# Completion semaphores for the double-buffered gate-table stores in the expert stage

A Trainium2 kernel in raw Bass, reviewed for correctness before it was run.

## The reference

~~~python
import math
import jax, jax.numpy as jnp
from jax import lax
import numpy as np
D_MODEL = 1024
BATCH = 1
SEQ = 512
DEPTH = 1
DEC_BATCH = 8
DEC_SEQ = 4
PAST_LEN = 2048
PAGE_SIZE = 128
N_META = 16
MLA_HEADS = 8
QK_NOPE = 64
QK_ROPE = 32
V_DIM = 64
Q_RANK = 256
KV_RANK = 128
ROPE_THETA = 10000.0
Q_BLOCK = 128
SM_SCALE = (QK_NOPE + QK_ROPE) ** -0.5
ML_HEADS = 4
ML_DH = 128
ML_W = ML_HEADS * ML_DH
CHUNK = 64
MLA_W = MLA_HEADS * V_DIM
MIX_W = MLA_W + ML_W
O_CQ = 0
O_CKV = O_CQ + Q_RANK
O_KR = O_CKV + KV_RANK
O_MQ = O_KR + QK_ROPE
O_MK = O_MQ + ML_W
O_MV = O_MK + ML_W
O_MO = O_MV + ML_W
O_G = O_MO + ML_W
IN_W = O_G + 2 * ML_HEADS
PEER_HEADS = 8
N_KEYS = 128
N_EXPERTS = N_KEYS * N_KEYS
PEER_DQ = 256
PEER_TOPK = 16
PEER_BLOCK = 256
DN_ALPHA = (2.0 * DEPTH) ** 0.25
DN_BETA = (8.0 * DEPTH) ** -0.25
EPS = 1e-5
kernel_name = "hymba_mla_mlstm_peer_step"
def layer_norm(x, g, b):
    xf = x.astype(jnp.float32)
    mu = xf.mean(-1, keepdims=True)
    var = jnp.square(xf - mu).mean(-1, keepdims=True)
    return ((xf - mu) * lax.rsqrt(var + EPS) * g + b).astype(x.dtype)
def rms_norm(x, g):
    xf = x.astype(jnp.float32)
    return (xf * lax.rsqrt(jnp.square(xf).mean(-1, keepdims=True) + 1e-6) * g).astype(x.dtype)
def rope(x, pos):
    half = QK_ROPE // 2
    inv = ROPE_THETA ** (-jnp.arange(half, dtype=jnp.float32) / half)
    ang = pos.astype(jnp.float32)[:, None] * inv
    ang = ang.reshape((ang.shape[0],) + (1,) * (x.ndim - 3) + (half,))
    cos, sin = jnp.cos(ang), jnp.sin(ang)
    xf = x.astype(jnp.float32)
    x1, x2 = xf[..., :half], xf[..., half:]
    return jnp.concatenate([x1 * cos - x2 * sin, x1 * sin + x2 * cos], axis=-1).astype(x.dtype)
def mixer_project(h, pos, w_in, b_gates, q_norm_g, w_qb, kv_norm_g, w_kvb):
    B, T, _ = h.shape
    z = jnp.einsum('btd,de->bte', h, w_in)
    c_q = z[..., O_CQ:O_CKV]
    c_kv = z[..., O_CKV:O_KR]
    k_r = z[..., O_KR:O_MQ]
    q = jnp.einsum('btr,re->bte', rms_norm(c_q, q_norm_g), w_qb).reshape(B, T, MLA_HEADS, QK_NOPE + QK_ROPE)
    q_nope, q_rope = q[..., :QK_NOPE], rope(q[..., QK_NOPE:], pos)
    w_uk = w_kvb.reshape(KV_RANK, MLA_HEADS, QK_NOPE + V_DIM)[..., :QK_NOPE]
    q_lat = jnp.einsum('bthd,chd->bthc', q_nope, w_uk)
    ckv = rms_norm(c_kv, kv_norm_g)
    kpe = rope(k_r, pos)
    mq = z[..., O_MQ:O_MK].reshape(B, T, ML_HEADS, ML_DH)
    mk = z[..., O_MK:O_MV].reshape(B, T, ML_HEADS, ML_DH) * (ML_DH ** -0.5)
    mv = z[..., O_MV:O_MO].reshape(B, T, ML_HEADS, ML_DH)
    og = jax.nn.sigmoid(z[..., O_MO:O_G])
    gates = z[..., O_G:].astype(jnp.float32) + b_gates.astype(jnp.float32)
    ig = gates[..., :ML_HEADS]
    lf = jax.nn.log_sigmoid(gates[..., ML_HEADS:])
    return q_lat, q_rope, ckv, kpe, mq, mk, mv, ig, lf, og
def mla_attend(q_lat, q_rope, q_pos, ckv, kpe, k_pos):
    s = jnp.einsum('bqhc,bkc->bhqk', q_lat, ckv) + jnp.einsum('bqhr,bkr->bhqk', q_rope, kpe)
    s = s.astype(jnp.float32) * SM_SCALE
    s = jnp.where(k_pos[None, :] <= q_pos[:, None], s, -jnp.inf)
    p = jax.nn.softmax(s, axis=-1).astype(ckv.dtype)
    return jnp.einsum('bhqk,bkc->bqhc', p, ckv)
def mla_prompt(q_lat, q_rope, ckv, kpe):
    B, T, H, C = q_lat.shape
    n_blk = -(-T // Q_BLOCK)
    pad = n_blk * Q_BLOCK - T
    qlb = jnp.pad(q_lat, ((0, 0), (0, pad), (0, 0), (0, 0))).reshape(B, n_blk, Q_BLOCK, H, C).transpose(1, 0, 2, 3, 4)
    qrb = jnp.pad(q_rope, ((0, 0), (0, pad), (0, 0), (0, 0))).reshape(B, n_blk, Q_BLOCK, H, QK_ROPE).transpose(1, 0, 2, 3, 4)
    pos_b = jnp.arange(n_blk * Q_BLOCK).reshape(n_blk, Q_BLOCK)
    k_pos = jnp.arange(T)
    out = lax.map(lambda a: mla_attend(a[0], a[1], a[2], ckv, kpe, k_pos), (qlb, qrb, pos_b))
    return out.transpose(1, 0, 2, 3, 4).reshape(B, n_blk * Q_BLOCK, H, C)[:, :T]
def mlstm_chunk(state, q, k, v, ig, lf):
    C0, n0, m0 = state
    q, k, v = (a.astype(jnp.float32) for a in (q, k, v))
    L = q.shape[1]
    b = jnp.cumsum(lf, axis=1).transpose(0, 2, 1)
    igh = ig.transpose(0, 2, 1)
    causal = jnp.tril(jnp.ones((L, L), dtype=bool))
    D = jnp.where(causal, b[..., :, None] - b[..., None, :] + igh[..., None, :], -jnp.inf)
    inter = b + m0[..., None]
    m = jnp.maximum(inter, D.max(-1))
    w = jnp.exp(D - m[..., None])
    a = jnp.exp(inter - m)
    wqk = w * jnp.einsum('blhd,bshd->bhls', q, k)
    num = a[..., None] * jnp.einsum('bhvk,blhk->bhlv', C0, q) + jnp.einsum('bhls,bshv->bhlv', wqk, v)
    den = a * jnp.einsum('bhk,blhk->bhl', n0, q) + wqk.sum(-1)
    h = num / jnp.maximum(jnp.abs(den), jnp.exp(-m))[..., None]
    bL = b[..., -1]
    dec = bL[..., None] - b + igh
    mL = jnp.maximum(bL + m0, dec.max(-1))
    ws = jnp.exp(dec - mL[..., None])
    aL = jnp.exp(bL + m0 - mL)
    CL = aL[..., None, None] * C0 + jnp.einsum('bhs,bshv,bshk->bhvk', ws, v, k)
    nL = aL[..., None] * n0 + jnp.einsum('bhs,bshk->bhk', ws, k)
    return (CL, nL, mL), h.transpose(0, 2, 1, 3)
def mlstm_prompt(q, k, v, ig, lf):
    B, T = q.shape[:2]
    f32 = jnp.float32
    state = (jnp.zeros((B, ML_HEADS, ML_DH, ML_DH), f32), jnp.zeros((B, ML_HEADS, ML_DH), f32),
             jnp.zeros((B, ML_HEADS), f32))
    state, h_meta = mlstm_chunk(state, q[:, :N_META], k[:, :N_META], v[:, :N_META], ig[:, :N_META], lf[:, :N_META])
    nc = (T - N_META) // CHUNK
    def split(a):
        a = a[:, N_META:]
        return a.reshape((B, nc, CHUNK) + a.shape[2:]).swapaxes(0, 1)
    state, h_rest = lax.scan(lambda s, xs: mlstm_chunk(s, *xs), state, tuple(split(a) for a in (q, k, v, ig, lf)))
    h_rest = h_rest.swapaxes(0, 1).reshape(B, nc * CHUNK, ML_HEADS, ML_DH)
    return state, jnp.concatenate([h_meta, h_rest], axis=1)
def mixer_output(o_lat, h_ml, og, w_kvb, mh_norm_g, w_o, dtype):
    B, T = o_lat.shape[:2]
    w_uv = w_kvb.reshape(KV_RANK, MLA_HEADS, QK_NOPE + V_DIM)[..., QK_NOPE:]
    o_mla = jnp.einsum('bthc,chv->bthv', o_lat, w_uv).reshape(B, T, MLA_W)
    mu = h_ml.mean(-1, keepdims=True)
    var = jnp.square(h_ml - mu).mean(-1, keepdims=True)
    hn = ((h_ml - mu) * lax.rsqrt(var + EPS)).reshape(B, T, ML_W)
    o_ml = (hn * mh_norm_g).astype(dtype) * og
    return jnp.einsum('bte,ed->btd', jnp.concatenate([o_mla.astype(dtype), o_ml], axis=-1), w_o)
def peer_block(x, w_pq, sub_keys, expert_u, expert_v):
    n = x.shape[0]
    q = jnp.einsum('nd,de->ne', x, w_pq).reshape(n, PEER_HEADS, 2, PEER_DQ // 2)
    s = jnp.einsum('nhpc,hpkc->nhpk', q, sub_keys).astype(jnp.float32)
    sv, si = lax.top_k(s, PEER_TOPK)
    cand = (sv[:, :, 0, :, None] + sv[:, :, 1, None, :]).reshape(n, PEER_HEADS, PEER_TOPK * PEER_TOPK)
    cv, ci = lax.top_k(cand, PEER_TOPK)
    e1 = jnp.take_along_axis(si[:, :, 0], ci // PEER_TOPK, axis=-1)
    e2 = jnp.take_along_axis(si[:, :, 1], ci % PEER_TOPK, axis=-1)
    experts = e1 * N_KEYS + e2
    g = jax.nn.softmax(cv, axis=-1)
    act = jax.nn.gelu(jnp.einsum('nhkd,nd->nhk', expert_u[experts], x).astype(jnp.float32))
    return jnp.einsum('nhk,nhkd->nd', (g * act).astype(x.dtype), expert_v[experts])
def peer(h, w_pq, sub_keys, expert_u, expert_v):
    shp = h.shape
    x = h.reshape(-1, D_MODEL)
    N = x.shape[0]
    nb = -(-N // PEER_BLOCK)
    xb = jnp.pad(x, ((0, nb * PEER_BLOCK - N), (0, 0))).reshape(nb, PEER_BLOCK, D_MODEL)
    out = lax.map(lambda xx: peer_block(xx, w_pq, sub_keys, expert_u, expert_v), xb)
    return out.reshape(-1, D_MODEL)[:N].reshape(shp)
def setup_inputs(seed: int = 0) -> dict:
    key = jax.random.key(seed)
    ks = jax.random.split(key, 32)
    nrm = jax.random.normal
    f32 = jnp.float32
    n_pages = PAST_LEN // PAGE_SIZE
    n_used = DEC_BATCH * n_pages
    n_pool = n_used + n_used // 4
    page_table = jax.random.permutation(ks[0], n_pool)[:n_used].reshape(DEC_BATCH, n_pages).astype(jnp.int32)
    def gain(k, shape):
        return 1.0 + 0.02 * nrm(k, shape, f32)
    b_gates = jnp.concatenate([0.1 * nrm(ks[1], (DEPTH, ML_HEADS), f32),
                               jnp.linspace(3.0, 6.0, ML_HEADS, dtype=f32)[None] + 0.1 * nrm(ks[2], (DEPTH, ML_HEADS), f32)], axis=-1)
    return {
        "x_prompt": nrm(ks[3], (BATCH, SEQ, D_MODEL), f32),
        "x_sample": nrm(ks[4], (DEC_BATCH, DEC_SEQ, D_MODEL), f32),
        "cache_ckv": nrm(ks[5], (DEPTH, n_pool, PAGE_SIZE, KV_RANK), f32),
        "cache_kpe": nrm(ks[6], (DEPTH, n_pool, PAGE_SIZE, QK_ROPE), f32),
        "page_table": page_table,
        "state_C": 0.1 * nrm(ks[7], (DEPTH, DEC_BATCH, ML_HEADS, ML_DH, ML_DH), f32),
        "state_n": 0.1 * nrm(ks[8], (DEPTH, DEC_BATCH, ML_HEADS, ML_DH), f32),
        "state_m": nrm(ks[9], (DEPTH, DEC_BATCH, ML_HEADS), f32),
        "meta_tokens": nrm(ks[10], (N_META, D_MODEL), f32),
        "ln_in_g": gain(ks[11], (D_MODEL,)),
        "ln_in_b": 0.02 * nrm(ks[12], (D_MODEL,), f32),
        "w_in": nrm(ks[13], (DEPTH, D_MODEL, IN_W), f32) * D_MODEL ** -0.5,
        "b_gates": b_gates,
        "q_norm_g": gain(ks[14], (DEPTH, Q_RANK)),
        "w_qb": nrm(ks[15], (DEPTH, Q_RANK, MLA_HEADS * (QK_NOPE + QK_ROPE)), f32) * Q_RANK ** -0.5,
        "kv_norm_g": gain(ks[16], (DEPTH, KV_RANK)),
        "w_kvb": nrm(ks[17], (DEPTH, KV_RANK, MLA_HEADS * (QK_NOPE + V_DIM)), f32) * KV_RANK ** -0.5,
        "mh_norm_g": gain(ks[18], (DEPTH, ML_W)),
        "w_o": nrm(ks[19], (DEPTH, MIX_W, D_MODEL), f32) * (MIX_W ** -0.5 * DN_BETA),
        "ln1_g": gain(ks[20], (DEPTH, D_MODEL)),
        "ln1_b": 0.02 * nrm(ks[21], (DEPTH, D_MODEL), f32),
        "w_pq": nrm(ks[22], (DEPTH, D_MODEL, PEER_HEADS * PEER_DQ), f32) * D_MODEL ** -0.5,
        "sub_keys": nrm(ks[23], (DEPTH, PEER_HEADS, 2, N_KEYS, PEER_DQ // 2), f32) * (PEER_DQ // 2) ** -0.5,
        "expert_u": nrm(ks[24], (DEPTH, N_EXPERTS, D_MODEL), f32) * D_MODEL ** -0.5,
        "expert_v": nrm(ks[25], (DEPTH, N_EXPERTS, D_MODEL), f32) * DN_BETA,
        "ln2_g": gain(ks[26], (DEPTH, D_MODEL)),
        "ln2_b": 0.02 * nrm(ks[27], (DEPTH, D_MODEL), f32),
    }
def reference(x_prompt, x_sample, cache_ckv, cache_kpe, page_table, state_C, state_n, state_m,
              meta_tokens, ln_in_g, ln_in_b, w_in, b_gates, q_norm_g, w_qb, kv_norm_g, w_kvb,
              mh_norm_g, w_o, ln1_g, ln1_b, w_pq, sub_keys, expert_u, expert_v, ln2_g, ln2_b):
    B = x_prompt.shape[0]
    DB, S = x_sample.shape[:2]
    dt = x_prompt.dtype
    meta = jnp.broadcast_to(meta_tokens[None].astype(dt), (B, N_META, D_MODEL))
    hp = layer_norm(jnp.concatenate([meta, x_prompt], axis=1), ln_in_g, ln_in_b)
    hs = layer_norm(x_sample, ln_in_g, ln_in_b)
    T = hp.shape[1]
    past_len = page_table.shape[1] * cache_ckv.shape[2]
    pos_p = jnp.arange(T)
    pos_s = past_len + jnp.arange(S)
    k_pos_s = jnp.arange(past_len + S)
    ckv_p_l, kpe_p_l, C_p_l, n_p_l, m_p_l = [], [], [], [], []
    ckv_s_l, kpe_s_l, C_s_l, n_s_l, m_s_l = [], [], [], [], []
    for l in range(DEPTH):
        q_lat, q_rope, ckv, kpe, mq, mk, mv, ig, lf, og = mixer_project(
            hp, pos_p, w_in[l], b_gates[l], q_norm_g[l], w_qb[l], kv_norm_g[l], w_kvb[l])
        o_lat = mla_prompt(q_lat, q_rope, ckv, kpe)
        (Cp, np_, mp), h_ml = mlstm_prompt(mq, mk, mv, ig, lf)
        a_p = mixer_output(o_lat, h_ml, og, w_kvb[l], mh_norm_g[l], w_o[l], dt)
        hp = layer_norm(DN_ALPHA * hp + a_p, ln1_g[l], ln1_b[l])
        hp = layer_norm(DN_ALPHA * hp + peer(hp, w_pq[l], sub_keys[l], expert_u[l], expert_v[l]), ln2_g[l], ln2_b[l])
        ckv_p_l.append(ckv); kpe_p_l.append(kpe)
        C_p_l.append(Cp.astype(dt)); n_p_l.append(np_.astype(dt)); m_p_l.append(mp.astype(dt))
        q_lat, q_rope, ckv, kpe, mq, mk, mv, ig, lf, og = mixer_project(
            hs, pos_s, w_in[l], b_gates[l], q_norm_g[l], w_qb[l], kv_norm_g[l], w_kvb[l])
        ckv_all = jnp.concatenate([cache_ckv[l][page_table].reshape(DB, past_len, KV_RANK).astype(ckv.dtype), ckv], axis=1)
        kpe_all = jnp.concatenate([cache_kpe[l][page_table].reshape(DB, past_len, QK_ROPE).astype(kpe.dtype), kpe], axis=1)
        o_lat = mla_attend(q_lat, q_rope, pos_s, ckv_all, kpe_all, k_pos_s)
        st = (state_C[l].astype(jnp.float32), state_n[l].astype(jnp.float32), state_m[l].astype(jnp.float32))
        (Cs, ns, ms), h_ml = mlstm_chunk(st, mq, mk, mv, ig, lf)
        a_s = mixer_output(o_lat, h_ml, og, w_kvb[l], mh_norm_g[l], w_o[l], dt)
        hs = layer_norm(DN_ALPHA * hs + a_s, ln1_g[l], ln1_b[l])
        hs = layer_norm(DN_ALPHA * hs + peer(hs, w_pq[l], sub_keys[l], expert_u[l], expert_v[l]), ln2_g[l], ln2_b[l])
        ckv_s_l.append(ckv); kpe_s_l.append(kpe)
        C_s_l.append(Cs.astype(dt)); n_s_l.append(ns.astype(dt)); m_s_l.append(ms.astype(dt))
    y_prompt = hp[:, N_META:]
    y_sample = hs
    return (y_prompt, y_sample,
            jnp.stack(ckv_p_l), jnp.stack(kpe_p_l), jnp.stack(C_p_l), jnp.stack(n_p_l), jnp.stack(m_p_l),
            jnp.stack(ckv_s_l), jnp.stack(kpe_s_l), jnp.stack(C_s_l), jnp.stack(n_s_l), jnp.stack(m_s_l))
_drawn_inputs = setup_inputs
def setup_inputs(seed=0):
    import zlib
    import numpy as np
    out = dict(_drawn_inputs(seed))
    spreads = {}
    factors = {'q_norm_g': 7.058, 'kv_norm_g': 2.749, 'mh_norm_g': 3.405, 'ln2_g': 2.788, 'ln2_b': 3.118}
    for name, (base, spread) in spreads.items():
        noise = np.random.default_rng([zlib.crc32(name.encode()), seed]).standard_normal(out[name].shape)
        drawn = base * np.exp(spread * noise) if base else spread * noise
        out[name] = __import__('jax').numpy.asarray(drawn.astype(out[name].dtype))
    for name, factor in factors.items():
        out[name] = (out[name] * factor).astype(out[name].dtype)
    return out
~~~

## The kernel before

This version failed with a semaphore race:

~~~text
SemaphoreRace: Activation (I-5835) waits for semaphore $219 gs >= 16, which can be met by SP (I-1133) (incremented it to 16) and also by SP (I-1135) (incremented it to 32): on hardware the wait may pass after either.
~~~

Parts that the change does not touch are left out, as marked.

~~~python
from contextlib import ExitStack
import concourse.bass as bass
from concourse import mybir
ALU = mybir.AluOpType
ACT = mybir.ActivationFunctionType
F32 = mybir.dt.float32
F32R = mybir.dt.float32r
I32 = mybir.dt.int32
U32 = mybir.dt.uint32
AX = mybir.AxisListType.X
D = 1024
KD = D // 128
NS = 32
SB, SS = 8, 4
NPR = 528
NT = NS + NPR
TR = 112
TI = NT // TR
ST = TI - 1
S0 = ST * TR
GW = (S0, TR)
G0 = (0, S0)
ND, TD = 3, 128
NG = S0 - ND * TD
NH, NOPE, ROPE, VD = 8, 64, 32, 64
MH, DH = 4, 128
QR, KVR = 256, 128
SM_SCALE = float((NOPE + ROPE) ** -0.5)
PAGES, PAGE = 16, 128
PH, NK, TOPK = 8, 128, 16
ALPHA = float(2.0 ** 0.25)
BIG = 1e30
SLOTS = PH * TOPK
RECORD = KVR + PAGE + ROPE
Z0W = QR + KVR + ROPE + 2 * MH
CONSTS = dict(ident=128, iota=128, ones=128, mask=TI * NT, ltd0=TR, ltdc=TR, lt01=TR, ltz=TR, smask=SB * NS, sellast=128,
              lsel=NS, selb=SB, lastb=SB, pmask=1, cos=TI * 16, sin=TI * 16)
VECS = dict(qg=QR, kvg=KVR, mhg=MH * DH, bg=2 * MH, m0=TI * MH)
# ... lines 39 to 44 left out
CO, C_END = offsets(CONSTS)
VO, V_END = offsets(VECS, C_END)
SMALL = V_END
NB = 4
RING = 6
HALF = TD // 2
NHALF = 2 * ND
XT0 = 5608
H0 = XT0 + KD * NT
TOP = 53000
def build(nc, x, consts, vecs, lnin, ln1, ln2, w_in, w_qb, w_uk, w_uv, w_o, w_pq, sub_keys,
          eu, ev, euv, cache, pages, ct0, nt0,
          o_y, o_ckv, o_kpe, o_c, o_n, o_m, o_cs, o_ns):
    with ExitStack() as ctx:
        ps = ctx.enter_context(nc.psum_tensor("ps", [128, 8, 512], F32))
        ptab = ctx.enter_context(nc.sbuf_tensor("ptab", [1, SB * PAGES], I32))
        def sem(name):
            return ctx.enter_context(nc.semaphore(name))
        gates = nc.dram_tensor("gates", [NHALF * NK, NK * HALF], F32, kind="Internal").ap()
        hrow = nc.dram_tensor("hrow", [S0, D], F32, kind="Internal").ap()
        whole = ExitStack()
        lo = whole.enter_context(nc.sbuf_tensor("lo", [128, H0], F32))
        hi = whole.enter_context(nc.sbuf_tensor("hi", [128, TOP - H0], F32))
# ... lines 68 to 121 left out
        LNV = H0 + TI * D
# ... lines 123 to 129 left out
        ZK = Z0 + TI * Z0W
# ... lines 131 to 135 left out
        WQB = 38256
# ... lines 137 to 141 left out
        QRT = Q0 + 4 * NT
        qrT = view(QRT, 2, NT)
        QRK = QRT + 2 * NT
        qrk = view(QRK, TI, NH * ROPE, rows=TR)
        QL = QRK + TI * NH * ROPE
# ... lines 147 to 150 left out
        WUK = 51876
        wuk, wuv = view(WUK, 4, 128), view(WUK + 512, NH * VD)
        CT = QRK + 1024
# ... lines 154 to 171 left out
        MK = CO["mask"][0]
        skT = view(MK, 16, NK)
        pqT = view(MK + 2048, 2, S0)
        WO = TT0
# ... lines 176 to 178 left out
        XM = LN1 + 2 * D
        xm = view(XM, KD, S0)
        PB = XM + KD * S0
        HP = PAGES // 2
        even = [view(at, HP, RECORD) for at in (PB, 46436, 38244)]
        odd = [view(at, HP, RECORD) for at in (33384, 35688, 40548)]
        WPQ = 38244
        wpq = [view(WPQ + p * 4096, KD, 512) for p in range(2)]
        assert PB + HP * RECORD <= 33384 and PB <= ZK + 2 * TI * 512 and WPQ + 8192 <= 46436
        SW = 48740
# ... lines 189 to 196 left out
        SC = TT0
        sc = view(SC, ND + 1, 16, NK)
        scb = view(LNV, 16, NK, rows=TR)
        TK = SC + (ND + 1) * 2048
# ... lines 201 to 213 left out
        ES = SC + 2 * 2048
        eq = view(ES, PH, TOPK, TOPK)
        cand = view(ES, 4, 256)
        tks = view(ES + 1024, 4, 256)
        SLOT_A, SLOT_B = H0, SC
        wob = [view(at, KD, 512) for at in (SLOT_A, SLOT_B)]
        xmb = view(ES, KD, TR)
        ln1b = [view(ES + KD * TR, D, rows=TR), view(3888, D, rows=TR)]
        assert ES + KD * TR + D <= ES + 2048 and CO["smask"][0] + SB * NS <= 3888 and 3888 + D <= V_END
        idxg, gvalg = view(3456, 64).bitcast(U32), view(3520, 64)
        idxs = view(3632, SLOTS, rows=TR).bitcast(U32)
        gval = view(3760, SLOTS, rows=TR)
        adot, ga, hk = (view(4912 + n * RING, RING) for n in range(3))
        OH = PB
        oh1 = [view(OH + n * 4 * NK, 4, NK) for n in range(3)]
        oh2 = [view(OH + (3 + n) * 4 * NK, 4, NK) for n in range(3)]
        oe2 = [view(OH + (6 + n) * 4 * NK, 4, NK) for n in range(2)]
        ohT = view(OH + 32 * NK, 3, TD)
        STG = 36004
        stage = [view(STG + p * NK * HALF, NK, HALF) for p in range(2)]
        assert OH + 32 * NK + 3 * TD <= STG and STG + 2 * NK * HALF <= 52388
        uraw = [view(MK + p * D, D) for p in range(2)]
        vb = [view(XT0 + n * D, D) for n in range(NB)]
        gt = [view(PB + p * NHALF * 2 * HALF, NHALF, 2 * HALF) for p in range(2)]
        hd = [view(PB + 4 * ND * TD + p * ND * TD, ND * TD) for p in range(2)]
        ab = view(PB + 6 * ND * TD, 2, ND * TD)
        assert PB + 8 * ND * TD <= STG
        ring = [view(STG + n * 2 * D, 2, D) for n in range(RING)]
        AC = STG + RING * 2 * D
        hidg = view(AC, D)
        acc = [view(AC + D + e * D, D) for e in range(2)]
        gsum = view(AC + 3 * D, D)
        lnv2 = view(ES, 2, D)
        yt = view(TK, ND, D)
        placed = [0]
        def rounded(name, at, *dims):
            if at > placed[0]:
                ctx.enter_context(nc.sbuf_tensor(f"before_{name}", [128, at - placed[0]], F32))
            n = 1
            for d in dims:
                n *= d
            placed[0] = at + n
            return ctx.enter_context(nc.sbuf_tensor(name, [128, *dims], F32R))
        uh0 = rounded("uh0", 2432, D)[:, :]
        uh = [uh0, rounded("uh1", 3888, D)[:, :]]
        xh = rounded("xh", SLOT_A, KD, ND * TD)[:, :, :]
        ul1 = rounded("ul1", SLOT_A + KD * ND * TD, D)[:, :]
        xl = rounded("xl", SLOT_B, KD, ND * TD)[:, :, :]
        ul = [rounded("ul0", SLOT_B + KD * ND * TD, D)[:, :], ul1]
        def as32(ap):
            return ap.bitcast(F32)
        s = {n: sem(n) for n in (
            "x0_in x_in ident_in consts_in ln_in w_in0 w_in1 uk_in ct_in dve_step act_step "
            "var_ready std_ready ln_done ht_ps ht_done z_ps z_done ssq_ready rms_std "
            "tok_done tt_ps tt_done q_ps q_done rot_done qrt_ps qrt_done qrc_ready qrs_ps qs_ready "
            "ls_abs ls_log lf_ready cum_ps dg_ready dg_ps csbc_done "
            "mla_s mla_max mla_exp mla_p mla_tps mla_pt mla_o mla_done "
            "inter_ps numt_done numi_ps inter_done ml_m ml_w ml_qk ml_p ml_tps ml_pt ml_num ml_h hvar hstd ml_gated "
            "mlast_ps ws_lin ws_exp wsp_done vw_ready cst_ps cst_done sel_ready sel_ps sws_lin sws_exp wsb_done "
            "vwb_ready sst_ps sst_done c_in0 c_in1 c_in2 d_in0 d_in1 d_in2 "
            "sm_kr sm_kt sm_kc sm_s sm_max sm_mt sm_dg sm_mb sm_sub sm_exp sm_o sm_done "
            "keep_done wo_in ln1_in row_out xm_ps xm_done wo_ps res_done pq_in0 pq_in1 pq_ps pq_done sc_ps sc_done l1_done "
            "tk_lin tk_exp tk_pick tr_ps tr_done oh1_done oe2_done oh2_done gm_ps ev_done gs "
            "u_in0 u_in1 v_in0 v_in1 v_in2 v_in3 g_in0 g_in1 r_in0 r_in1 r_in2 r_in3 r_in4 r_in5 "
            "s_ps a_done h_done y_ps uh_done ul_done xh_done xl_done dot_done gg_done hk_done acc_done ln2_in hg_in gsum_done pt_in "
            "out_tok out_c out_cs out_y").split()}
        w_in_sem, pq_in, u_in, g_in = ([a, b] for a, b in (
            (s["w_in0"], s["w_in1"]), (s["pq_in0"], s["pq_in1"]), (s["u_in0"], s["u_in1"]), (s["g_in0"], s["g_in1"])))
        v_in = [s[f"v_in{n}"] for n in range(4)]
        r_in = [s[f"r_in{n}"] for n in range(RING)]
        c_in, d_in = [s[f"c_in{n}"] for n in range(3)], [s[f"d_in{n}"] for n in range(3)]
        NJ = TI * NH
        def tile(i):
            return slice(i * TR, (i + 1) * TR)
        def group(n):
            return slice(G0[n], G0[n] + GW[n])
        def bc(ap, axis, n):
            return ap.unsqueeze(axis).broadcast_to(ap.shape[:axis] + [n] + ap.shape[axis:]) if isinstance(ap.shape, list) \
                else ap.unsqueeze(axis).broadcast_to(list(ap.shape[:axis]) + [n] + list(ap.shape[axis:]))
        block = ctx.enter_context(nc.Block())
        @block.sync
        def _(sp):
            sp.dma_start(hid[:, 0, :], x[0:TR, :]).then_inc(s["x0_in"], 16)
            sp.dma_start(lnv, lnin[0:TR]).then_inc(s["ln_in"], 16)
            sp.dma_start(ident, consts[:, 0:128]).then_inc(s["ident_in"], 16)
            sp.dma_start(hid[:, 1:TI, :], x[TR:NT, :].rearrange("(i p) d -> p i d", p=TR)).then_inc(s["x_in"], 16)
            for c in range(5):
                if c >= 2:
                    sp.wait_ge(s["z_ps"], TI * (c - 1))
                sp.dma_start(wring[:, c % 2], w_in[c]).then_inc(w_in_sem[c % 2], 16)
                if c == 0:
                    sp.dma_start(lo[:, 128:C_END], consts[:, 128:C_END]).then_inc(s["consts_in"], 16)
                    sp.dma_start(lo[:, C_END:V_END], vecs).then_inc(s["consts_in"], 16)
                    sp.dma_start(ptab[:, :], pages).then_inc(s["pt_in"], 16)
            sp.dma_start(wuk, w_uk).then_inc(s["uk_in"], 16)
            sp.dma_start(wuv, w_uv).then_inc(s["uk_in"], 16)
            sp.wait_ge(s["z_ps"], 4 * TI)
            sp.dma_start(wqb, w_qb).then_inc(s["uk_in"], 16)
            sp.wait_ge(s["tok_done"], 1)
            sp.dma_start(o_ckv.rearrange("(i p) c -> p i c", p=TR), z0[:, :, QR:QR + KVR]).then_inc(s["out_tok"], 16)
            sp.dma_start(o_kpe.rearrange("(i p) c -> p i c", p=TR),
                         z0[:, :, QR + KVR:QR + KVR + ROPE]).then_inc(s["out_tok"], 16)
            sp.wait_ge(s["qs_ready"], 1)
            sp.dma_start(nst, nt0).then_inc(s["ct_in"], 16)
            sp.wait_ge(s["mla_s"], NJ)
            sp.dma_start(ct, ct0).then_inc(s["ct_in"], 16)
            def load_pages(b):
                with sp.Fori(0, HP // 4) as kq:
                    for r in range(4):
                        page = sp.value_load(ptab[0:1, bass.ds(kq * 4 + (b * PAGES + r), 1)], min_val=0, max_val=cache.shape[0] - 1)
                        sp.dma_start(even[b % 3][:, bass.ds(kq * 4 + r, 1), :].rearrange("p a c -> p (a c)"),
                                     cache[bass.ds(page, 1)].rearrange("a k c -> (a k) c")).then_inc(c_in[b % 3], 16)
            def load_queries(m, p):
                sp.dma_start(wpq[p] if m < 4 else wob[p], w_pq[m % 4]).then_inc(pq_in[p], 16)
            sp.wait_ge(s["mla_tps"], NJ)
            load_queries(0, 0)
            sp.wait_ge(s["keep_done"], 1)
            sp.wait_ge(s["ml_qk"], TI * MH)
            sp.wait_ge(s["out_tok"], 32)
            sp.dma_start(wo, w_o).then_inc(s["wo_in"], 16)
            sp.wait_ge(s["cst_done"], 1)
            sp.dma_start(o_c, cst[:, 0:512]).then_inc(s["out_c"], 16)
            sp.dma_start(o_n, cst[:, 512:516]).then_inc(s["out_c"], 16)
            sp.dma_start(o_m.rearrange("(i p) h -> p i h", p=TR), mabs).then_inc(s["out_c"], 16)
            sp.wait_ge(s["sst_done"], SB + 1)
            sp.dma_start(o_cs, ct).then_inc(s["out_cs"], 16)
            sp.dma_start(o_ns, nst).then_inc(s["out_cs"], 16)
            sp.dma_start(ln1v, ln1[0:TR]).then_inc(s["ln1_in"], 16)
            sp.dma_start(skT, sub_keys).then_inc(s["ln1_in"], 16)
            sp.wait_ge(s["out_c"], 48)
            load_queries(1, 1)
            sp.wait_ge(s["pt_in"], 16)
            sp.wait_ge(s["xm_ps"], 8)
            load_pages(0)
            sp.wait_ge(s["out_cs"], 32)
            load_pages(1)
            for i in range(ST):
                sp.wait_ge(s["ln_done"], TI + i + 1)
                sp.dma_start(hrow[tile(i), :], hid[:, i, :]).then_inc(s["row_out"], 16)
            for m in (2, 3):
                sp.wait_ge(s["pq_ps"], 4 * (m - 1))
                load_queries(m, m % 2)
            sp.wait_ge(s["pq_ps"], 16)
            load_pages(2)
            sp.wait_ge(s["row_out"], 16 * ST)
            sp.wait_ge(s["ht_done"], TI + ST)
            sp.dma_start(wob[0], w_o[:, :, 0:512]).then_inc(pq_in[0], 16)
            sp.wait_ge(s["l1_done"], 1)
            sp.dma_start(wob[1], w_o[:, :, 512:1024]).then_inc(pq_in[1], 16)
            for b in range(3, SB):
                sp.wait_ge(s["sm_o"], b - 2)
                load_pages(b)
            sp.wait_ge(s["tk_pick"], ND + 1)
            for n in range(2):
                sp.dma_start(ln1b[n], ln1[0:TR, n, :]).then_inc(s["ln1_in"], 16)
            def load_u(blk, p):
                sp.dma_start(uraw[p], eu[blk].rearrange("p k e -> p (k e)")).then_inc(u_in[p], 16)
            table = gates.rearrange("(d e) (b t) -> e d b t", d=NHALF, t=HALF)
            def load_gates(pair, p):
                src = table[:, :, bass.ds(pair * 2, 2), :]
                sp.dma_start(gt[p], src.rearrange("e d b t -> e d (b t)")).then_inc(g_in[p], 16)
            def store_gates(d):
                sp.wait_ge(s["ev_done"], HALF // 4 * (d + 1))
                sp.dma_start(gates[d * NK:(d + 1) * NK, :], stage[d % 2].rearrange("p e t -> p (e t)")).then_inc(s["gs"], 16)
            store_gates(0)
            store_gates(1)
            for m in (4, 5):
                sp.wait_ge(s["wo_ps"], 2 * ST + m - 3)
                load_queries(m, m % 2)
            store_gates(2)
            for m in (6, 7):
                sp.wait_ge(s["pq_ps"], 4 * (m - 1))
                load_queries(m, m % 2)
            store_gates(3)
            store_gates(4)
            sp.wait_ge(s["sc_ps"], 2 * 2 * PH)
            for p in range(2):
                load_u(p, p)
            store_gates(5)
            sp.wait_ge(s["xl_done"], 1)
            for p in range(NB):
                sp.dma_start(vb[p], ev[p]).then_inc(v_in[p], 16)
            sp.wait_ge(s["gs"], 16 * NHALF)
            for p in range(2):
                load_gates(p, p)
            for o in (0, NG):
                sp.dma_start(hidg[o:o + NG, :], hrow[0:NG, :]).then_inc(s["hg_in"], 16)
            for p in range(2):
                sp.wait_ge(s["ul_done"], p + 1)
                load_u(p + 2, p)
            def four(j):
                for q in range(4):
                    sp.wait_ge(s["ul_done"], j * 4 + (q - 1))
                    load_u(j * 4 + q, q % 2)
                    sp.wait_ge(s["y_ps"], j * 4 + (q - 3))
                    sp.dma_start(vb[q], ev[j * 4 + q]).then_inc(v_in[q], 16)
                    if q % 2 == 0:
                        sp.wait_ge(s["h_done"], j * 4 + (q - 2))
                        load_gates(j * 2 + q // 2, q // 2)
            with sp.Fori(1, 8) as j:
                four(j)
            sp.wait_ge(s["tk_pick"], ND + 2)
            sp.dma_start(lnv2, ln2).then_inc(s["ln2_in"], 16)
            sp.dma_start(yt, hrow[NG:S0, :].rearrange("(n p) d -> p n d", p=TD)).then_inc(s["ln2_in"], 16)
            with sp.Fori(8, 12) as j:
                four(j)
            sp.wait_ge(s["gsum_done"], 1)
            sp.dma_start(hidg[0:NG, :], gsum[NG:2 * NG, :]).then_inc(s["hg_in"], 16)
            with sp.Fori(12, NK // 4) as j:
                four(j)
            sp.wait_ge(s["ln_done"], 2 * TI + 1)
            sp.dma_start(o_y[0:NG, :], gsum[0:NG, :]).then_inc(s["out_y"], 16)
            sp.wait_ge(s["ln_done"], 2 * TI + 2)
            sp.dma_start(o_y[S0:NT, :], hid[:, ST, :]).then_inc(s["out_y"], 16)
            for n in range(ND):
                sp.wait_ge(s["ln_done"], 2 * TI + 3 + n)
                sp.dma_start(o_y[NG + n * TD:NG + (n + 1) * TD, :], yt[:, n, :]).then_inc(s["out_y"], 16)
            sp.wait_ge(s["out_y"], 16 * TI)
        @block.tensor
        def _(pe):
            pe.wait_ge(s["ident_in"], 16)
            def hidden_transposes(n):
                i = n % TI
                pe.wait_ge(s["ln_done"], n + 1)
                if n >= 2:
                    pe.wait_ge(s["ht_done"], n - 1)
                for k in range(KD):
                    last = nc.tensor.transpose(ps[:, 4 + 2 * (n % 2) + k // 4, (k % 4) * TR:(k % 4 + 1) * TR],
                                               hid[:, i, k * 128:(k + 1) * 128], ident[0:TR, 0:TR])
                last.then_inc(s["ht_ps"], 1)
            hidden_transposes(0)
            for g in range(4 * TI + 2 * MH):
                c, i = (g // TI, g % TI) if g < 4 * TI else (4, TI - 1)
                if g + 1 < TI:
                    hidden_transposes(g + 1)
                if i == 0 or g == 4 * TI:
                    pe.wait_ge(w_in_sem[c % 2], 16 * (c // 2 + 1))
                pe.wait_ge(s["ht_done"], i + 1)
                if g >= 4:
                    pe.wait_ge(s["z_done"], g - 3)
                for k in range(KD):
                    if c == 0:
                        last = nc.tensor.matmul(ps[0:TR, g % 4, 0:Z0W], hT[:, k, tile(i)], wring[:, 0, k, 0:Z0W],
# ... lines 457 to 775 left out
            def picks(d):
                pe.wait_ge(s["tk_pick"], d + 1)
                if d == 0:
                    pe.wait_ge(s["xm_done"], 12)
                for n in range(3):
                    last = nc.tensor.transpose(ps[:, 7, n * TD:(n + 1) * TD], pk[d][:, n, :], ident)
                last.then_inc(s["tr_ps"], 1)
            def tail_queries(b):
                m = 4 + b // 4
# ... lines 785 to 796 left out
            for g in range(ND * TD // 4):
                if g % (TD // 4) == 0:
                    picks(g // (TD // 4))
                pe.wait_ge(s["oh1_done"], g + 1)
                pe.wait_ge(s["oh2_done"], g + 1)
                if g >= 4:
                    pe.wait_ge(s["ev_done"], g - 3)
                for u in range(4):
                    last = nc.tensor.matmul(ps[:, g % 4, u * NK:(u + 1) * NK], oh1[g % 3][:, u, :], oh2[g % 3][:, u, :],
                                            start=True, stop=True)
                last.then_inc(s["gm_ps"], 1)
                if g == 30:
                    pe.wait_ge(s["xm_done"], 13)
# ... lines 810 to 814 left out
                if g == 43:
                    pe.wait_ge(s["tr_done"], 2)
                    hidden_transposes(TI + ST)
                    pe.wait_ge(s["ht_done"], TI + TI)
# ... lines 819 to 847 left out
            pe.wait_ge(s["sc_done"], 4 * PH)
            pe.wait_ge(s["tr_done"], ND)
            up(0, 1, None)
            four(0, first=True)
# ... lines 852 to 855 left out
        def _(act):
# ... lines 857 to 967 left out
            norm_roots(TI)
            def query_copy(b):
                act.wait_ge(s["pq_ps"], b + 1)
                if b >= 2:
                    act.wait_ge(s["sc_ps"], b - 1)
                if b < 2 * PH:
                    ins = copy(pqT[:, b % 2, :], ps[:, b % 4, 0:S0])
                else:
                    ins = copy(pqT[:, b % 2, 0:TR], ps[:, 4 + b % 2, 0:TR])
                ins.then_inc(s["pq_done"], 1)
            def score_copy(b):
                act.wait_ge(s["sc_ps"], b + 1)
                if b < 2 * PH:
                    ins = copy(sc[:, :, b, :], ps[:, 4 + b % 2, :].rearrange("p (i k) -> p i k", k=NK))
                else:
                    ins = copy(scb[:, b - 2 * PH, :], ps[0:TR, 6, 0:NK])
                ins.then_inc(s["sc_done"], 1)
            for b in range(2 * PH):
                query_copy(b)
                if b >= 1:
                    score_copy(b - 1)
            score_copy(2 * PH - 1)
            def softmax_exp(i):
                act.wait_ge(s["tk_lin"], i + 1)
                nc.scalar.activation(ex[:, i % 2], cv2[i % 2], ACT.Exp).then_inc(s["tk_exp"], 1)
            def sm_rows(b):
                act.wait_ge(c_in[b % 3], 16 * HP * (b // 3 + 1))
                act.wait_ge(d_in[b % 3], 16 * HP * (b // 3 + 1))
                if b >= 1:
                    act.wait_ge(s["sm_kt"], b)
                copy(kr[:, 0:HP, :], even[b % 3][:, :, KVR + PAGE:RECORD])
                copy(kr[:, HP:PAGES, :], odd[b % 3][:, :, KVR + PAGE:RECORD]).then_inc(s["sm_kr"], 1)
            def sm_keys(b):
                act.wait_ge(s["sm_kt"], b + 1)
                if b >= 2:
                    act.wait_ge(s["sm_s"], b - 1)
                copy(kT[b % 2].rearrange("p a k -> p (a k)"), ps[:, 2, :]).then_inc(s["sm_kc"], 1)
            for b in range(2):
                sm_rows(b)
                sm_keys(b)
            for b in range(SB):
                act.wait_ge(s["sm_sub"], b + 1)
                p = pT[b % 2]
                nc.scalar.activation(p[:, 0:PAGES, :], p[:, 0:PAGES, :], ACT.Exp, scale=SM_SCALE)
                nc.scalar.activation(p[0:NS, PAGES, :], p[0:NS, PAGES, :], ACT.Exp, scale=SM_SCALE).then_inc(s["sm_exp"], 1)
                if b + 2 < SB:
                    sm_rows(b + 2)
                    sm_keys(b + 2)
                if b % 2 == 0:
                    softmax_exp(b // 2)
            act.wait_ge(s["tk_pick"], ND + 1)
            for g in range(4):
                act.wait_ge(s["xm_ps"], 9 + g)
                copy(xmb[:, g, :], ps[:, 4 + g, 0:TR]).then_inc(s["xm_done"], 1)
            act.wait_ge(s["xm_ps"], 13)
            copy(xmb[:, 4:8, :], ps[:, 4, 0:MH * TR].rearrange("p (h t) -> p h t", h=MH)).then_inc(s["xm_done"], 1)
            def gates_copy(g):
                half = g // (HALF // 4)
                act.wait_ge(s["gm_ps"], g + 1)
                if half >= 2 and g % (HALF // 4) == 0:
                    act.wait_ge(s["gs"], 16 * (half - 1))
                at = 4 * (g % (HALF // 4))
                copy(stage[half % 2][:, :, at:at + 4].rearrange("p e t -> p t e"),
                     ps[:, g % 4, :].rearrange("p (t e) -> p t e", t=4)).then_inc(s["ev_done"], 1)
            for g in range(ND * TD // 4):
                if g % (TD // 4) == 0:
                    d = g // (TD // 4)
                    act.wait_ge(s["tr_ps"], d + 1)
                    if d >= 1:
                        act.wait_ge(s["oh1_done"], g)
                        act.wait_ge(s["oh2_done"], g)
                    copy(ohT.rearrange("p n t -> p (n t)"), ps[:, 7, 0:3 * TD]).then_inc(s["tr_done"], 1)
                gates_copy(g)
                if g == 39:
                    root(ST, TI + ST)
                if g == 43:
                    hidden_copies(TI + ST)
                if g >= 45 and g % 2 and g < 79:
                    b = (g - 45) // 2
                    if b < 2 * PH:
                        query_copy(2 * PH + b)
                    if b >= 1:
                        score_copy(2 * PH + b - 1)
                if g == 80:
                    copy(xh, hT[:, :, NG:S0]).then_inc(s["xh_done"], 1)
                if g in (84, 86):
                    p = (g - 84) // 2
                    act.wait_ge(u_in[p], 16)
                    copy(uh[p], uraw[p]).then_inc(s["uh_done"], 1)
            def expert_acts(j, q, n_free, more):
                act.wait_ge(s["s_ps"], j * 4 + (q + 1))
                if n_free is not None:
                    act.wait_ge(s["h_done"], n_free)
                nc.scalar.activation(ab[:, q % 2, :], ps[:, 6 + q % 2, 0:ND * TD], ACT.Gelu_apprx_tanh).then_inc(s["a_done"], 1)
                if more:
                    act.wait_ge(u_in[q % 2], j * 32 + 16 * ((q + 2) // 2 + 1))
                    copy(uh[q % 2], uraw[q % 2]).then_inc(s["uh_done"], 1)
                if q < 3:
                    act.wait_ge(s["dot_done"], j * 3 + (q + 1))
                    nc.scalar.activation(ga[:, 2 * q:2 * q + 2], adot[:, 2 * q:2 * q + 2], ACT.Gelu_apprx_tanh).then_inc(s["gg_done"], 1)
            for q in range(4):
                expert_acts(0, q, q - 1 if q >= 2 else None, True)
            with act.Fori(1, 4) as j:
                for q in range(4):
                    expert_acts(j, q, j * 4 + (q - 1), True)
            softmax_exp(ND + 1)
            with act.Fori(4, 13) as j:
                for q in range(4):
                    expert_acts(j, q, j * 4 + (q - 1), True)
            root(0, 2 * TI, rows=NG)
            with act.Fori(13, NK // 4 - 1) as j:
                for q in range(4):
                    expert_acts(j, q, j * 4 + (q - 1), True)
            for q in range(4):
                expert_acts(NK // 4 - 1, q, NK - 4 + q - 1, q < 2)
            root(ST, 2 * TI + 1)
            for n in range(ND):
                root(1 + n, 2 * TI + 2 + n, rows=TD)
        @block.gpsimd
        def _(pool):
            pool.wait_ge(s["pt_in"], 16)
            for b in range(SB):
                if b == 0:
                    pool.wait_ge(s["xm_ps"], 8)
                elif b == 2:
                    pool.wait_ge(s["pq_ps"], 2 * PH)
                elif b >= 3:
                    pool.wait_ge(s["sm_o"], b - 2)
                with pool.Fori(0, HP // 4) as kq:
                    for r in range(4):
                        page = pool.value_load(ptab[0:1, bass.ds(kq * 4 + (b * PAGES + HP + r), 1)], min_val=0,
                                               max_val=cache.shape[0] - 1)
                        pool.dma_start(odd[b % 3][:, bass.ds(kq * 4 + r, 1), :].rearrange("p a c -> p (a c)"),
                                       cache[bass.ds(page, 1)].rearrange("a k c -> (a k) c")).then_inc(d_in[b % 3], 16)
            for g in range(ND * TD // 4):
                t = 4 * (g % (TD // 4))
                pool.wait_ge(s["oe2_done"], g + 1)
                if g >= 3:
                    pool.wait_ge(s["gm_ps"], g - 2)
                nc.gpsimd.tensor_tensor(oh2[g % 3], oe2[g % 2], bc(ohT[:, 2, t:t + 4], 2, NK), ALU.mult).then_inc(s["oh2_done"], 1)
            pool.wait_ge(s["gs"], 16 * NHALF)
            for n in range(NG + SLOTS):
                if n >= RING:
                    pool.wait_ge(s["acc_done"], n - RING + 1)
                if n < NG:
                    rows, at = 128, idxg[:, n:n + 1]
                else:
                    if n == NG:
                        pool.wait_ge(s["tk_pick"], ND + 2)
                    rows, at = TR, idxs[:, n - NG:n - NG + 1]
                nc.gpsimd.indirect_dma_start(ring[n % RING][0:rows].rearrange("p a d -> p (a d)"), None, euv,
                                             bass.IndirectOffsetOnAxis(at, 0)).then_inc(r_in[n % RING], 16)
        @block.vector
        def _(dve):
            steps = [0]
            v = nc.vector
            def step(ins):
                steps[0] += 1
                ins.then_inc(s["dve_step"], 1)
                dve.wait_ge(s["dve_step"], steps[0])
            def layer_norm(row, i, n, g, b, r=TR):
                for a in range(2):
                    ins = v.bn_stats(st6[0:r, a, :], row[:, a * 512:(a + 1) * 512])
                step(ins)
                step(v.bn_aggr(mv2[0:r], st6[0:r, 0:2, :]))
                v.tensor_scalar(rs1[0:r], mv2[0:r, 1:2], 1e-5, None, ALU.add).then_inc(s["var_ready"], 1)
                v.scalar_tensor_tensor(row, row, mv2[0:r, 0:1], g[0:r], ALU.subtract, ALU.mult)
                dve.wait_ge(s["std_ready"], n + 1)
                step(v.reciprocal(rstd[0:r, i:i + 1], rstd[0:r, i:i + 1]))
                v.scalar_tensor_tensor(row, row, rstd[0:r, i:i + 1], b[0:r], ALU.mult, ALU.add).then_inc(s["ln_done"], 1)
            dve.wait_ge(s["x0_in"], 16)
            dve.wait_ge(s["ln_in"], 16)
            for i in range(TI):
                if i == 1:
                    dve.wait_ge(s["x_in"], 16)
                layer_norm(hid[:, i, :], i, i, lnv[:, 0, :], lnv[:, 1, :])
            dve.wait_ge(s["consts_in"], 32)
            dve.wait_ge(s["z_done"], TI)
            for i in range(TI):
                ckv, cq = z0[:, i, QR:QR + KVR], z0[:, i, 0:QR]
                v.tensor_tensor_reduce(junk[:, 0:KVR], ckv, ckv, 1.0, 0.0, ALU.mult, ALU.add, ssq[:, i, 0:1])
                step(v.tensor_tensor_reduce(junk[:, 256:512], cq, cq, 1.0, 0.0, ALU.mult, ALU.add, ssq[:, i, 1:2]))
            v.tensor_scalar(ssq[:, :, 0], ssq[:, :, 0], 1.0 / KVR, 1e-6, ALU.mult, ALU.add)
            v.tensor_scalar(ssq[:, :, 1], ssq[:, :, 1], 1.0 / QR, 1e-6, ALU.mult, ALU.add).then_inc(s["ssq_ready"], 1)
            x1, x2 = z0[:, :, QR + KVR:QR + KVR + 16], z0[:, :, QR + KVR + 16:QR + KVR + 32]
            t4 = [rtmp[:, n].rearrange("p (i r) -> p i r", i=TI) for n in range(4)]
            v.tensor_tensor(t4[0], x1, cos, ALU.mult)
            v.tensor_tensor(t4[1], x2, sin, ALU.mult)
            v.tensor_tensor(t4[2], x1, sin, ALU.mult)
            step(v.tensor_tensor(t4[3], x2, cos, ALU.mult))
            v.tensor_tensor(x1, t4[0], t4[1], ALU.subtract)
            step(v.tensor_tensor(x2, t4[2], t4[3], ALU.add))
            for c in range(4):
                v.tensor_copy(kp4[:, :, c, :], z0[:, :, QR + KVR:QR + KVR + ROPE])
            dve.wait_ge(s["rms_std"], 1)
            step(v.reciprocal(ssq, ssq))
            for i in range(TI):
                ckv, cq = z0[:, i, QR:QR + KVR], z0[:, i, 0:QR]
                v.scalar_tensor_tensor(ckv, ckv, ssq[:, i, 0:1], const("kvg", rows=TR), ALU.mult, ALU.mult)
                ins = v.scalar_tensor_tensor(cq, cq, ssq[:, i, 1:2], const("qg", rows=TR), ALU.mult, ALU.mult)
            ins.then_inc(s["tok_done"], 1)
# ... lines 1169 to 1374 left out
            def best_sums(t, n, h0, r):
# ... lines 1376 to 1383 left out
                if h0:
                    step(v.tensor_copy(tsum[0:r], cv[:, :, 0]))
                    v.tensor_tensor(cv, cv, bc(tsum[0:r], 2, TOPK), ALU.subtract).then_inc(s["tk_lin"], 1)
            def chosen(p, out, r):
                if p == 0:
# ... lines 1389 to 1397 left out
            def finish(n, out, r):
                dve.wait_ge(s["tk_exp"], n + 1)
                step(v.tensor_reduce(tsum[0:r], ex[0:r, n % 2], AX, ALU.add))
                step(v.reciprocal(tsum[0:r], tsum[0:r]))
                return v.tensor_tensor(out.rearrange("p (h k) -> p h k", h=PH), ex[0:r, n % 2], bc(tsum[0:r], 2, TOPK), ALU.mult)
            def choice(t, part):
# ... lines 1404 to 1408 left out
                if part == 3:
                    ins = finish(t, out[:, 2], 128)
                    if t == ND:
                        step(ins)
                        step(v.scalar_tensor_tensor(out[:, 0], out[:, 0], float(NK), out[:, 1], ALU.mult, ALU.add))
                        for o in (0, NG):
                            v.tensor_copy(idxg[o:o + NG], out[o:o + NG, 0, o:o + NG])
                            ins = v.tensor_copy(gvalg[o:o + NG], out[o:o + NG, 2, o:o + NG])
                    ins.then_inc(s["tk_pick"], 1)
            for q0 in range(0, 2 * PH, 4):
                dve.wait_ge(s["sc_done"], q0 + 4)
# ... lines 1420 to 1469 left out
            for g in range(ND * TD // 4):
                t = 4 * (g % (TD // 4))
                dve.wait_ge(s["tr_done"], g // (TD // 4) + 1)
                if g >= 2:
                    dve.wait_ge(s["oh2_done"], g - 1)
                v.tensor_tensor(oe2[g % 2], bc(iota, 1, 4), bc(ohT[:, 1, t:t + 4], 2, NK), ALU.is_equal).then_inc(s["oe2_done"], 1)
                if g >= 3:
                    dve.wait_ge(s["gm_ps"], g - 2)
                v.tensor_tensor(oh1[g % 3], bc(iota, 1, 4), bc(ohT[:, 0, t:t + 4], 2, NK), ALU.is_equal).then_inc(s["oh1_done"], 1)
                if g == 38:
                    dve.wait_ge(s["ln1_in"], 64)
# ... lines 1481 to 1509 left out
            def expert_gates(j, q, n_free):
                dve.wait_ge(g_in[q // 2], j * 16 + 16)
                dve.wait_ge(s["a_done"], j * 4 + (q + 1))
                if n_free is not None:
                    dve.wait_ge(s["y_ps"], n_free)
                v.tensor_tensor(hd[q % 2].rearrange("p (d t) -> p d t", d=NHALF), ab[:, q % 2].rearrange("p (d t) -> p d t", d=NHALF),
                                gt[q // 2][:, :, (q % 2) * HALF:(q % 2 + 1) * HALF], ALU.mult).then_inc(s["h_done"], 1)
            front, back = (gvalg, 128), (gval, TR)
            def late_choice(part):
# ... lines 1519 to 1524 left out
                if part == 7:
                    step(finish(ND + 1, gval, TR))
                    step(v.scalar_tensor_tensor(pkg[0:TR, 2], pkg[0:TR, 0], float(NK), pkg[0:TR, 1], ALU.mult, ALU.add))
                    v.tensor_copy(idxs, pkg[0:TR, 2]).then_inc(s["tk_pick"], 1)
            def four(j, of, row, off, first=False, last=False, parts=None):
                for q in range(4):
# ... lines 1531 to 1615 left out
def kernel(**inputs):
# ... lines 1617 to 1660 left out
    for name, v in ins.items():
        v = np.ascontiguousarray(v)
        arrays[name] = v
        args.append(nc.dram_tensor(name, v.shape, mybir.dt.from_np(v.dtype), kind="ExternalInput").ap())
    for name, shape in outs.items():
        args.append(nc.dram_tensor(name, shape, F32, kind="ExternalOutput").ap())
# ... lines 1667 to 1678 left out
~~~

## The change

ACT transposes the gate matrices into two staging buffers, and SP stores them half-tile by half-tile into the DRAM table `gates`. The change gives each staging buffer its own completion semaphore, so that ACT's wait before refilling a buffer names only stores out of that buffer. SP and GpSimd, which previously waited for one total, now wait for both semaphores before the table is read back and before the staging space becomes the gather ring.

~~~diff
--- before.py
+++ after.py
@@ -272,14 +272,15 @@
             "mlast_ps ws_lin ws_exp wsp_done vw_ready cst_ps cst_done sel_ready sel_ps sws_lin sws_exp wsb_done "
             "vwb_ready sst_ps sst_done c_in0 c_in1 c_in2 d_in0 d_in1 d_in2 "
             "sm_kr sm_kt sm_kc sm_s sm_max sm_mt sm_dg sm_mb sm_sub sm_exp sm_o sm_done "
             "keep_done wo_in ln1_in row_out xm_ps xm_done wo_ps res_done pq_in0 pq_in1 pq_ps pq_done sc_ps sc_done l1_done "
-            "tk_lin tk_exp tk_pick tr_ps tr_done oh1_done oe2_done oh2_done gm_ps ev_done gs "
+            "tk_lin tk_exp tk_pick tr_ps tr_done oh1_done oe2_done oh2_done gm_ps ev_done gs0 gs1 "
             "u_in0 u_in1 v_in0 v_in1 v_in2 v_in3 g_in0 g_in1 r_in0 r_in1 r_in2 r_in3 r_in4 r_in5 "
             "s_ps a_done h_done y_ps uh_done ul_done xh_done xl_done dot_done gg_done hk_done acc_done ln2_in hg_in gsum_done pt_in "
             "out_tok out_c out_cs out_y").split()}
         w_in_sem, pq_in, u_in, g_in = ([a, b] for a, b in (
             (s["w_in0"], s["w_in1"]), (s["pq_in0"], s["pq_in1"]), (s["u_in0"], s["u_in1"]), (s["g_in0"], s["g_in1"])))
+        gs = [s["gs0"], s["gs1"]]
         v_in = [s[f"v_in{n}"] for n in range(4)]
         r_in = [s[f"r_in{n}"] for n in range(RING)]
         c_in, d_in = [s[f"c_in{n}"] for n in range(3)], [s[f"d_in{n}"] for n in range(3)]
         NJ = TI * NH
@@ -373,9 +374,9 @@
                 src = table[:, :, bass.ds(pair * 2, 2), :]
                 sp.dma_start(gt[p], src.rearrange("e d b t -> e d (b t)")).then_inc(g_in[p], 16)
             def store_gates(d):
                 sp.wait_ge(s["ev_done"], HALF // 4 * (d + 1))
-                sp.dma_start(gates[d * NK:(d + 1) * NK, :], stage[d % 2].rearrange("p e t -> p (e t)")).then_inc(s["gs"], 16)
+                sp.dma_start(gates[d * NK:(d + 1) * NK, :], stage[d % 2].rearrange("p e t -> p (e t)")).then_inc(gs[d % 2], 16)
             store_gates(0)
             store_gates(1)
             for m in (4, 5):
                 sp.wait_ge(s["wo_ps"], 2 * ST + m - 3)
@@ -392,9 +393,10 @@
             store_gates(5)
             sp.wait_ge(s["xl_done"], 1)
             for p in range(NB):
                 sp.dma_start(vb[p], ev[p]).then_inc(v_in[p], 16)
-            sp.wait_ge(s["gs"], 16 * NHALF)
+            for n in range(2):
+                sp.wait_ge(gs[n], 16 * ND)
             for p in range(2):
                 load_gates(p, p)
             for o in (0, NG):
                 sp.dma_start(hidg[o:o + NG, :], hrow[0:NG, :]).then_inc(s["hg_in"], 16)
@@ -1024,9 +1026,9 @@
             def gates_copy(g):
                 half = g // (HALF // 4)
                 act.wait_ge(s["gm_ps"], g + 1)
                 if half >= 2 and g % (HALF // 4) == 0:
-                    act.wait_ge(s["gs"], 16 * (half - 1))
+                    act.wait_ge(gs[half % 2], 16 * (half // 2))
                 at = 4 * (g % (HALF // 4))
                 copy(stage[half % 2][:, :, at:at + 4].rearrange("p e t -> p t e"),
                      ps[:, g % 4, :].rearrange("p (t e) -> p t e", t=4)).then_inc(s["ev_done"], 1)
             for g in range(ND * TD // 4):
@@ -1104,9 +1106,10 @@
                 pool.wait_ge(s["oe2_done"], g + 1)
                 if g >= 3:
                     pool.wait_ge(s["gm_ps"], g - 2)
                 nc.gpsimd.tensor_tensor(oh2[g % 3], oe2[g % 2], bc(ohT[:, 2, t:t + 4], 2, NK), ALU.mult).then_inc(s["oh2_done"], 1)
-            pool.wait_ge(s["gs"], 16 * NHALF)
+            for n in range(2):
+                pool.wait_ge(gs[n], 16 * ND)
             for n in range(NG + SLOTS):
                 if n >= RING:
                     pool.wait_ge(s["acc_done"], n - RING + 1)
                 if n < NG:
~~~

## The check

The check is the build for the chip, then a run in the instruction-level simulator with its race detector on. The run must end, and the outputs must be finite and agree with the reference within bounds. The ways it can end:

A. it passes
B. a data race: two accesses to the same memory (SBUF, PSUM or DRAM) that nothing orders, a PSUM bank conflict among them
C. a semaphore race: a wait that different increments can meet, or an increment or clear that is not ordered with a wait and can change what the wait sees
D. deadlock or hang: instructions wait on each other for ever, whether the build finds the cycle, the simulator stops, or the run times out
E. NaN or inf turns up in an output or on the way
F. wrong values: finite, but they differ from the reference by more than the check allows
G. a read of memory that was never written or still holds another tile's data, or an access out of bounds
H. the build refuses the kernel: no space, an operand or instruction that the hardware rules do not allow, or a check of the builder such as low-precision accumulation
I. the chip stops the program with an error

## The review, before the run

**Counts.** `NHALF` is 6 and `HALF // 4` is 16, so the 96 groups form six halves. Stores 0, 2, 4 add 16 each to `gs[0]`, and stores 1, 3, 5 add 16 each to `gs[1]`. Both end at 48, which is `16 * ND`, so the final waits on SP and GpSimd can be met and mean that all six stores have landed.

**ACT's reuse waits.** `act.wait_ge(gs[half % 2], 16 * (half // 2))` gives:
- half 2: `gs0 >= 16`, store 0
- half 3: `gs1 >= 16`, store 1
- half 4: `gs0 >= 32`, stores 0 and 2
- half 5: `gs1 >= 32`, stores 1 and 3

Each one is the last store out of `stage[half % 2]`. Halves 0 and 1 need none.

**Can another increment meet these waits?** The old fault was stores 0 and 1 in flight together on one semaphore. Store 2 now has to meet `ev_done >= 48`, and those copies come after ACT's `gs0 >= 16`. So store 2 cannot be issued before store 0 has landed and the wait has passed. The same holds for stores 1 and 3 (`ev_done >= 64`), stores 2 and 4 (80), and stores 3 and 5 (96). At most one DMA per semaphore is in flight. This meets the DMA page's rule of one semaphore per in-flight slot.

**Deadlock.** No wait became stronger.
- Store 2 sits behind `wo_ps >= 2 * ST + 2`, which PE reaches after its g = 30 block. ACT needs store 2 only at g = 64.
- Store 3 sits behind `pq_ps >= 24`, the eighth tail query. ACT copies that one at g = 59 and needs store 3 at g = 80.

**DRAM and ring reuse.** `load_gates` follows both SP waits, so it reads a complete table. `ring`, `hidg`, `acc` and `gsum` lie over `stage` (`STG` to `STG + 16384`). The first gather and the `hidg` loads follow the paired waits. DVE's use of `acc` should follow `r_in`, though that code is not shown.

**Layout.** `stage` is (first key, second key, token). The store puts it at row `d * NK + e`, column `b * HALF + t`, and `table` reads back the same order. Block `j * 4 + q` takes pair `j * 2 + q // 2`, part `q % 2`, as `expert_gates` does.

**Later loops, not reached before if the detector stopped at g = 32.**
- `g_in`: a reload waits `h_done >= j*4 + q - 2`, the last reader.
- `u_in`: ACT's thresholds are 32, 32, 48, 48 plus `32 * j`, matching the loads. Reloads wait on `ul_done`.
- `vb[q]`: a reload waits `y_ps >= j*4 + q - 3`, the previous user.
- Gathers: 32 trips of 6 equal `NG + SLOTS` = 192. Reuse waits on `acc_done`.
- `out_y`: five stores against `16 * TI`.

**Names and budget.** All visible uses of `s["gs"]` are replaced. A use left in an omitted part would be a KeyError at build. By count `gs` is the 120th name, and the old message calls it $219, so numbering appears to start at 100. The list grows from 154 to 155 names and would end at $254, inside the 256 semaphores. Only one number is left above it, which is safe only if the block and loops need none or one.

**Uninitialised reads and numerics.** No address, operand or arithmetic changes, so neither is newly at risk.

**Least trusted place.** The omitted DVE and PE expert code deserves the least trust. It runs after the point of the previous report and may hide an ordering fault that the old failure masked. The semaphore protocol in the change itself closes.

A 0.68, B 0.09, C 0.07, D 0.03, E 0.01, F 0.06, G 0.02, H 0.04, I 0.00

Forecast: A

## The result

The version deadlocked.

~~~text
DeadlockException: Deadlock detected!
simulate(): machine quiescent with 18 timeline(s) still parked — deadlock:
  core 0 I-10577: parked on SemWait { wait: SyncWait { sync_type: semaphore, id: 112, ant_name: Some("std_ready"), wait_mode: sem_ge_imm, wait_value: Some(10), wait_reg: None }, receive_overhead_ns: 7 }
  core 0 I-10579: parked on DeviceAcquire { device: Engine { engine: DVE, component: WAIT_STAGE }, role: OTHER, parts: DeviceParts { mask: 65535, mode: 0 } }
  core 0 I-10581: parked on DeviceAcquire { device: Engine { engine: DVE, component: WAIT_STAGE }, role: OTHER, parts: DeviceParts { mask: 65535, mode: 0 } }
  core 0 I-1141: parked on SemWait { wait: SyncWait { sync_type: semaphore, id: 218, ant_name: Some("ev_done"), wait_mode: sem_ge_imm, wait_value: Some(48), wait_reg: None }, receive_overhead_ns: 0 }
  core 0 I-12176: parked on DeviceAcquire { device: Engine { engine: Activation, component: WAIT_STAGE }, role: OTHER, parts: DeviceParts { mask: 65535, mode: 0 } }
  core 0 I-3997: parked on SemWait { wait: SyncWait { sync_type: semaphore, id: 214, ant_name: Some("oh1_done"), wait_mode: sem_ge_imm, wait_value: Some(40), wait_reg: None }, receive_overhead_ns: 12 }
  core 0 I-5850: parked on SemWait { wait: SyncWait { sync_type: semaphore, id: 217, ant_name: Some("gm_ps"), wait_mode: sem_ge_imm, wait_value: Some(40), wait_reg: None }, receive_overhead_ns: 8 }
  core 0 I-5852: parked on DeviceAcquire { device: Engine { engine: Activation, component: WAIT_STAGE }, role: OTHER, parts: DeviceParts { mask: 65535, mode: 0 } }
  core 0 I-5854: parked on DeviceAcquire { device: Engine { engine: Activation, component: WAIT_STAGE }, role: OTHER, parts: DeviceParts { mask: 65535, mode: 0 } }
  core 0 I-5856: parked on DeviceAcquire { device: Engine { engine: Activation, component: WAIT_STAGE }, role: OTHER, parts: DeviceParts { mask: 65535, mode: 0 } }
  core 0 I-5858: parked on DeviceAcquire { device: Engine { engine: Activation, component: WAIT_STAGE }, role: OTHER, parts: DeviceParts { mask: 65535, mode: 0 } }
  core 0 I-5860: parked on DeviceAcquire { device: Engine { engine: Activation, component: WAIT_STAGE }, role: OTHER, parts: DeviceParts { mask: 65535, mode: 0 } }
  core 0 I-5862: parked on DeviceAcquire { device: Engine { engine: Activation, component: WAIT_STAGE }, role: OTHER, parts: DeviceParts { mask: 65535, mode: 0 } }
  core 0 I-5863: parked on DeviceAcquire { device: Engine { engine: Activation, component: WAIT_STAGE }, role: OTHER, parts: DeviceParts { mask: 65535, mode: 0 } }
[cut]
~~~

## The repair

A later version passed the same check. Against the failing version:

~~~diff
--- before.py
+++ after.py
@@ -1034,19 +1034,19 @@
             for g in range(ND * TD // 4):
                 if g % (TD // 4) == 0:
                     d = g // (TD // 4)
                     act.wait_ge(s["tr_ps"], d + 1)
                     if d >= 1:
                         act.wait_ge(s["oh1_done"], g)
                         act.wait_ge(s["oh2_done"], g)
                     copy(ohT.rearrange("p n t -> p (n t)"), ps[:, 7, 0:3 * TD]).then_inc(s["tr_done"], 1)
                 gates_copy(g)
-                if g == 39:
+                if g == 37:
                     root(ST, TI + ST)
                 if g == 43:
                     hidden_copies(TI + ST)
                 if g >= 45 and g % 2 and g < 79:
                     b = (g - 45) // 2
                     if b < 2 * PH:
                         query_copy(2 * PH + b)
                     if b >= 1:
                         score_copy(2 * PH + b - 1)
~~~

## Why

The fault lies in where two unchanged lines stand. ACT takes the root for tile `ST`'s norm in the gate loop's trip 39, one trip too late for DVE.

**DVE.** The norm is `layer_norm`, which contains `dve.wait_ge(s["std_ready"], n + 1)`. The message shows `std_ready` awaited at 10, so `n` is 9. `TI` is 560 / 112 = 5 and `ST` is 4, so 9 is `TI + ST`. The call itself lies in lines left out, but the semaphores place it. From the loop head to the `oh1_done` increment every line of a DVE trip is printed, and none is a norm. PE is parked on `oh1_done` at 40, having passed 39, so the count is exactly 39. DVE has therefore done trip 38's increment and not trip 39's. It stands in the tail of trip 38, at or after `if g == 38:`.

**ACT.** The matching root is `root(ST, TI + ST)`, under `if g == 39:`. It stands after `gates_copy(g)` in the same trip. `gates_copy(39)` begins with `act.wait_ge(s["gm_ps"], g + 1)`, which is the parked wait for `gm_ps` at 40. Pool and DVE wait for `gm_ps` at `g - 2`, so 40 would be their trip 42, which DVE has not reached and Pool cannot reach without `oe2_done` at 43. The root is thus behind a wait that has not passed.

**PE.** `gm_ps` becomes 40 after the matmuls of trip 39. They stand behind `pe.wait_ge(s["oh1_done"], g + 1)`, parked at 40. The increment that makes it 40 is DVE's comparison in trip 39, which comes after the norm in trip 38.

The cycle is:
- DVE, tail of trip 38, needs ACT's root, which follows `gates_copy(39)`.
- ACT, at `gates_copy(39)`, needs PE's trip 39.
- PE, at the head of trip 39, needs DVE's trip 39.

SP's wait for `ev_done` at 48 is store 2 (16 * 3) and is a victim. So are the instructions parked in the DVE and Activation wait stages.

The semaphore change did not create this. The lines for trips 38 and 39 are the same in the version before, whose run stopped at `gs` >= 16. That value belongs to half 2, trip 32 (16 * (2 - 1)). With that wait cured, the run went seven trips further.

**The repair** moves the root to `if g == 37:`. After `gates_copy(37)` ACT has needed `gm_ps` no higher than 38, hence `oh1_done` no higher than 38, which DVE gives before its trip 38. While ACT waits in the root for DVE's variance, DVE can still reach its norm. From its head to its `oh1_done` increment, trip 38 asks for `tr_done` at 2 (given by ACT in trip 32), `oh2_done` at 37 and `gm_ps` at 36. PE's trip 35 needs `ev_done` at 32, and ACT has already given 38. The cycle is cut, so this is a cure. The repair diff is this one line, and the later version passed with the `gs0`/`gs1` lines as changed here, so those lines are sound and not part of this fault.

By the same count `g == 38` should also do, since trip 38's `oh1_done` comes before DVE's norm (not run).

The body of `root` is left out. That it waits on `var_ready` and increments `std_ready` is inferred from the names, the matching index and the repair. The message is cut and does not show Pool's place, and nothing shown explains I-12176 among the Activation waiters.

## On a chip

A chip would very probably hang too, because the cycle consists of the program's own semaphore waits on instructions that their engines run in program order and needs no simulator rule. The Trainium skill's page "Debugging Trainium Hangs" names an unsatisfiable set of semaphore waits as a cause of kernel hangs; no chip run is shown.

## The review in hindsight

The step that went wrong is "No wait became stronger." It took the unchanged waits as proven. The earlier run had stopped at trip 32, so that run had met none of ACT's waits after that point. The review noted that itself, "not reached before if the detector stopped at g = 32", but then moved on to the expert loops; in the rest of the gate loop, trips 33 to 95, it had looked at the stores and what they wait for, not at the root and the norm.

The norm call on DVE is in lines left out, but printed lines raised the question. DVE has `if g == 38:` with a wait for `ln1_in`. ACT has `root(ST, TI + ST)` in trip 39, after `gates_copy(g)`. `layer_norm` waits for `std_ready`, and PE needs `oh1_done` at `g + 1`. If the norm sits in trip 38, ACT's trip 39 can never finish its copy. That conditional could have been worked out.

The review was right on the changed semaphores: the counts, reuse waits and budget held when the later version passed. Its warning that the old failure might mask an ordering fault was right in kind, but it pointed to the expert code.

## What to carry to other kernels

When a fix lets a run get past an earlier stop, the waits after that stop are unproven, even where the diff leaves them alone. Walk them as if they were new. Where two engines exchange results inside a loop that also couples them trip by trip, write down the trip and the place within it for each side: a helper step placed after trip g + 1's coupled work cannot serve a partner that waits in trip g before giving what trip g + 1 needs.
